# A change to a kernel

A Trainium2 kernel in Tile for eight cores. Each change is traced through the code before it is run; then its result is given, and at the end why.

## The inputs

From the reference program:

~~~python
D_MODEL = 1024
BATCH = 1
SEQ = 1024
DEPTH = 1
N_META = 16
DN_HEAD_DIM = 128
DN_HEADS = D_MODEL // DN_HEAD_DIM
DN_KEY_DIM = DN_HEADS * DN_HEAD_DIM
DN_VAL_DIM = DN_HEADS * DN_HEAD_DIM
QKV_DIM = 2 * DN_KEY_DIM + DN_VAL_DIM
DN_CONV = 4
CHUNK = 64
LEAD_PAD = (-N_META) % CHUNK
POOL_GROUPS = 4
POOL_WINDOWS = (2, 4, 8, 16)
POOL_GROUP_DIM = D_MODEL // 8
POOL_WIDTH = POOL_GROUPS * POOL_GROUP_DIM
POOL_OUT_GROUP = D_MODEL // POOL_GROUPS
N_BRANCHES = 2
SPLIT_SIZES = (QKV_DIM, DN_VAL_DIM, DN_HEADS, DN_HEADS, POOL_WIDTH, N_BRANCHES * D_MODEL)
IN_DIM = QKV_DIM + DN_VAL_DIM + 2 * DN_HEADS + POOL_WIDTH + N_BRANCHES * D_MODEL
D_FF = 256 * ((8 * D_MODEL // 3 + 255) // 256)
FFN_CONV = 3
NORM_EPS = 1e-6
kernel_name = 'hybrid_gdn_pool_meta_block'
_drawn_inputs = setup_float32
def setup_float32(seed: int = 0) -> dict:
    key = jax.random.key(0)
    ks = jax.random.split(key, 16)
    f32 = jnp.float32
    def normal(k, shape, scale):
        return jax.random.normal(k, shape, f32) * scale
    x = normal(ks[0], (BATCH, SEQ, D_MODEL), 1.0)
    meta_tokens = normal(ks[1], (N_META, D_MODEL), 1.0)
    norm_mix = 1.0 + normal(ks[2], (DEPTH, D_MODEL), 0.02)
    w_in = normal(ks[3], (DEPTH, D_MODEL, IN_DIM), D_MODEL ** -0.5)
    conv_qkv = normal(ks[4], (DEPTH, DN_CONV, QKV_DIM), DN_CONV ** -0.5)
    a_log = jnp.log(jax.random.uniform(ks[5], (DEPTH, DN_HEADS), f32, 1.0, 16.0))
    dt = jnp.exp(jax.random.uniform(ks[6], (DEPTH, DN_HEADS), f32, math.log(1e-3), math.log(1e-1)))
    dt_bias = dt + jnp.log(-jnp.expm1(-dt))
    head_norm = 1.0 + normal(ks[7], (DEPTH, DN_HEAD_DIM), 0.02)
    w_pool = normal(ks[8], (DEPTH, POOL_GROUPS, POOL_GROUP_DIM, POOL_OUT_GROUP), POOL_GROUP_DIM ** -0.5)
    pool_scale = 1.0 + normal(ks[9], (DEPTH, D_MODEL), 0.02)
    w_out = normal(ks[10], (DEPTH, D_MODEL, D_MODEL), D_MODEL ** -0.5)
    norm_ffn = 1.0 + normal(ks[11], (DEPTH, D_MODEL), 0.02)
    w_up = normal(ks[12], (DEPTH, D_MODEL, 2 * D_FF), D_MODEL ** -0.5)
    conv_ffn = normal(ks[13], (DEPTH, FFN_CONV, 2 * D_FF), FFN_CONV ** -0.5)
    w_down = normal(ks[14], (DEPTH, D_FF, D_MODEL), D_FF ** -0.5)
    norm_final = 1.0 + normal(ks[15], (D_MODEL,), 0.02)
    return {'x': x, 'meta_tokens': meta_tokens, 'norm_mix': norm_mix, 'w_in': w_in,
            'conv_qkv': conv_qkv, 'a_log': a_log, 'dt_bias': dt_bias, 'head_norm': head_norm,
            'w_pool': w_pool, 'pool_scale': pool_scale, 'w_out': w_out, 'norm_ffn': norm_ffn,
            'w_up': w_up, 'conv_ffn': conv_ffn, 'w_down': w_down, 'norm_final': norm_final}
def setup_float32(seed=0):
    import zlib
    import numpy as np
    out = dict(_drawn_inputs(seed))
    spreads = {}
    factors = {'norm_mix': 3.842,
     'head_norm': 27.535,
     'pool_scale': 22.164,
     'norm_ffn': 15.14,
     'norm_final': 8.173}
    for name, (base, spread) in spreads.items():
        noise = np.random.default_rng([zlib.crc32(name.encode()), seed]).standard_normal(out[name].shape)
        drawn = base * np.exp(spread * noise) if base else spread * noise
        out[name] = __import__('jax').numpy.asarray(drawn.astype(out[name].dtype))
    for name, factor in factors.items():
        out[name] = (out[name] * factor).astype(out[name].dtype)
    return out
def setup_inputs():
    return {k: jnp.asarray(v).astype(jnp.bfloat16) for k, v in setup_float32(0).items()}
~~~

## The kernel

This version passes the check below. Parts that the changes do not touch are left out, as marked.

~~~python
import numpy as np
import ml_dtypes
from concourse import mybir
import concourse.bass as bass
from concourse.libnrt import PhysicalAddress, get_dma_mask_from_physical, logical_to_physical_core_id
BF = mybir.dt.bfloat16
EN = mybir.EngineType
F32 = mybir.dt.float32
U16 = mybir.dt.uint16
ACT = mybir.ActivationFunctionType
ALU = mybir.AluOpType
EPS = 1e-6
# ... lines 13 to 51 left out
def kernel(tc, ins, outs):
    nc = tc.nc
    out = outs[0]
    V, S, T, G = nc.vector, nc.scalar, nc.tensor, nc.gpsimd
    cb_np, triu_np, masks_np, bands_np = _consts()
    cb_d = nc.inline_tensor(cb_np, name="cbf")
# ... lines 58 to 61 left out
    with tc.sbuf_pool(name="cst", bufs=1) as C, tc.sbuf_pool(name="wts", bufs=1) as W, tc.tile_pool(name="dr", bufs=1, space=bass.MemoryType.DRAM) as DR:
        apool = tc.sbuf_pool(name="apool", bufs=1)
        A = apool.__enter__()
# ... lines 65 to 72 left out
        wq = A.tile([128, 8, 384], BF, name="wq")
        def load_x(c):
            nc.sync.dma_start(out=xs[c][:] if c < 4 else xs[c], in_=xv[128 * c:128 * (c + 1), :])
        cbf = C.tile([128, 256], BF, name="cbf")
# ... lines 77 to 80 left out
        wt = A.tile([128, 8, 512], BF, name="wt")
# ... lines 82 to 113 left out
        lm = A.tile([128, 7, 2, 128], U16, name="lm")
        nc.sync.dma_start(out=lm[:].rearrange("p a b c -> p (a b c)"), in_=masks_d[:, :])
        for i, off in enumerate((pid * 128 + 3072, pid * 128 + 4624, pid * 128 + 5648, (pid // 2) * 128 + 4112)):
            nc.sync.dma_start(out=wt[:, :, 128 * i:128 * (i + 1)], in_=win_v[:, :, bass.ds(off, 128)])
        hnb = A.tile([128, 128], BF, name="hnb")
# ... lines 119 to 121 left out
        wp = A.tile([128, 128], BF, name="wp")
        nc.sync.dma_start(out=wp[:], in_=ins["w_pool"][0, 0])
        psb = A.tile([128, 128], BF, name="psb")
# ... lines 125 to 151 left out
        gns = C.tile([128, 28], F32, name="gns")
# ... lines 153 to 155 left out
        xT = A.tile([128, 8, 8, 128], BF, name="xT")
        with tc.psum_pool(name="pb", bufs=3) as PB, tc.psum_pool(name="p1", bufs=1) as P1P, tc.psum_pool(name="p2", bufs=2) as P2P, \
                tc.psum_pool(name="pm", bufs=2) as PM, \
                tc.sbuf_pool(name="wk", bufs=1) as K, tc.sbuf_pool(name="wr", bufs=2) as KR, tc.sbuf_pool(name="sm", bufs=3) as M:
            def big(shape, dt=F32):
                return PB.tile(shape, dt, name="big", tag="big")
            def mm(shape, dt=F32):
                return PM.tile(shape, dt, name="mm", tag="mm")
# ... lines 164 to 180 left out
            def front_dg(c):
                n = 16 if c < 0 else 128
                dgs[c] = KR.tile([128, 128], BF, name="dg")
                V.tensor_scalar(dgs[c][0:n, 0:n], cbf[0:n, 0:n], rstds[c][0:n, :], None, ALU.mult)
            def front_tr(c):
                n, xt = toks(c)
                if c < 0:
                    pxs[c] = [mm([128, 4, n]) for h in range(2)]
                elif c in (0, 2):
                    pxs[c] = [big([128, 4, n]) for h in range(2)]
                else:
                    pxs[c] = [P2P.tile([128, 4, n], F32, name="px", tag="p2") for h in range(2)]
                for k in range(8):
                    T.matmul(pxs[c][k // 4][:, k % 4, :], xt[:, 128 * k:128 * (k + 1)], dgs[c][0:n, 0:n], start=True, stop=True)
            def front_ev(c, eng=(0, 1)):
                for h in range(2):
                    dst = xTm[:, 4 * h:4 * h + 4, 0:16] if c < 0 else xT[:, c, 4 * h:4 * h + 4, :]
                    if eng[h]:
                        S.copy(dst, pxs[c][h][:])
                    else:
                        V.tensor_copy(dst, pxs[c][h][:])
            def front(c):
                front_dg(c)
                front_tr(c)
                front_ev(c)
            GM, G0, G1 = ("m", 16, 1, 0, 8), ("a", 128, 4, 16, 0), ("b", 128, 4, 528, 4)
            qkb = {g[0]: K.tile([128, 3, g[1] * g[2]], BF, name="qkb" + g[0]) for g in (GM, G0, G1)}
            egb, D, DD, qd, kbv, NQ, qs, rk, vq, kbs, kbe, kds, WU, NG = ({} for _ in range(14))
            KQV = (1, 0, 2)
# ... lines 210 to 212 left out
            pps, pgcs, pDs, pcs, ths, sqs, pBs = ({} for _ in range(7))
            def proj_mm(g, i):
                nm, n, m, off, _ = g
# ... lines 216 to 220 left out
                c0 = (off - 16) // 128
# ... lines 222 to 224 left out
            def proj_ev(g, i):
                nm, n, m, off, _ = g
                src = pps[nm, i][:] if nm == "m" else pps[nm, i][:].rearrange("p c t -> p (c t)")
                dst = pre[:, i, 3 + off:3 + off + n * m]
                if i == 0:
                    V.tensor_copy(dst, src)
                else:
                    S.copy(dst, src)
            def proj(g, parts=KQV):
                for i in parts:
                    proj_mm(g, i)
                    proj_ev(g, i)
            def gates_mm(pab, lo, cs):
                for c in cs:
                    for k in range(8):
                        T.matmul(pab[:, c - lo, :], xTm[:, k, :] if c == 8 else xT[:, c, k, :], wab[:, k, :], start=(k == 0), stop=(k == 7))
            def gates_0(pab, lo, hi):
                v = {a: b[:, lo:hi] for a, b in f9.items()}
                V.tensor_scalar(v["x1"], pab[:, :, 0], ea[:, 1:2], None, ALU.add)
                S.activation(v["tb"], pab[:, :, 1], ACT.Tanh, scale=0.5)
                S.activation(v["ab"], v["x1"], ACT.Abs)
                S.activation(v["e"], v["ab"], ACT.Exp, scale=-1.0)
            def gates_1(lo, hi):
                v = {a: b[:, lo:hi] for a, b in f9.items()}
                G.tensor_scalar(v["hb"], v["tb"], 0.25, 0.25, ALU.mult, ALU.add)
                G.tensor_scalar(v["nb"], v["tb"], -0.5, -0.5, ALU.mult, ALU.add)
                V.tensor_scalar(v["y"], v["e"], -0.307, 1.0, ALU.mult, ALU.add)
                V.tensor_tensor(v["y"], v["y"], v["e"], ALU.mult)
                S.activation(v["E"], v["y"], ACT.Exp)
                V.tensor_scalar(v["w"], v["e"], 1.0, None, ALU.add)
                V.tensor_tensor(v["de"], v["w"], v["E"], ALU.add)
                V.reciprocal(v["de"], v["de"])
                V.tensor_tensor(v["nu"], v["w"], v["E"], ALU.subtract)
                V.tensor_tensor(v["nu"], v["nu"], v["de"], ALU.mult)
                V.scalar_tensor_tensor(v["nu"], v["nu"], 2.0, v["y"], ALU.mult, ALU.add)
                V.scalar_tensor_tensor(v["nu"], v["x1"], 0.0, v["nu"], ALU.max, ALU.add)
                V.tensor_tensor(v["g"], v["nu"], nea[:, lo:hi], ALU.mult)
            def gates_2(lo, hi):
                v = {a: b[:, lo:hi] for a, b in f9.items()}
                pgc = mm([128, 2, hi - lo])
                T.matmul(pgc[:, 0], triuf, v["g"], start=True, stop=True)
                T.matmul(pgc[:, 1], ones[:], v["g"], start=True, stop=True)
                V.tensor_copy(e27[:, 0:2, lo:hi], pgc[:])
                V.tensor_scalar(v["ng"], e27[:, 0, lo:hi], -1.0, None, ALU.mult)
            def gates_3(lo, hi):
                V.tensor_tensor(e27[:, 2, lo:hi], e27[:, 1, lo:hi], e27[:, 0, lo:hi], ALU.subtract)
                S.activation(x27[:, :, lo:hi], e27[:, :, lo:hi], ACT.Exp)
            def decay_mm(g):
                nm, n, m, off, gc = g
                p = pDs[nm] = big([128, m, n])
                for j in range(m):
                    T.matmul(p[:, j, :], f9["g"][0:n, gc + j:gc + j + 1].to_broadcast([n, 128]), triuf[0:n, 0:n], start=(j == 0), stop=True, skip_group_check=True)
                egb[nm] = K.tile([128, m, n], BF, name="egb" + nm, tag="egbm" if nm == "m" else "egb")
                S.activation(egb[nm][:], p[:], ACT.Exp)
            def decay_mask(g):
                nm, n, m, off, gc = g
                T.matmul(pDs[nm][0:n], cbf[0:n, 0:n], cbf[0:n, 128:128 + n].unsqueeze(1).to_broadcast([n, m, n]), start=False, stop=True, skip_group_check=True)
                D[nm] = K.tile([128, m, n], BF, name="D" + nm, tag="Dm" if nm == "m" else "D")
            def decay_D(g):
                nm, n, m, off, gc = g
                for j in range(m):
                    S.activation(D[nm][0:n, j, :], pDs[nm][0:n, j, :], ACT.Exp, bias=f9["ng"][0:n, gc + j:gc + j + 1])
            def decay_q(g):
                nm, n, m, off, gc = g
                qd[nm] = K.tile([128, m, n], BF, name="qd" + nm)
                G.tensor_tensor(qd[nm][:], qkb[nm][:, 1, :].rearrange("p (j t) -> p j t", t=n), egb[nm][:], ALU.mult)
            def decay(g):
                decay_mm(g)
                decay_mask(g)
                decay_q(g)
                decay_D(g)
            def conv_mm(g, s):
                nm, n, m, off, gc = g
                N, i = n * m, KQV[s]
                p = pcs[nm, s] = big([128, N])
                for j in range(4):
                    T.matmul(p[:], diag[:, 4 * i + j, :], pre[:, i, off + j:off + j + N], start=(j == 0), stop=(j == 3))
            def conv_th(g, s):
                nm, n, m, off, gc = g
                th = KR.tile([128, n * m], BF, name="th" + nm, tag="thm" if nm == "m" else "th")
                S.activation(th[:], pcs[nm, s][:], ACT.Tanh, scale=0.5)
                V.scalar_tensor_tensor(qkb[nm][:, s, :], th[:], 1.0, pcs[nm, s][:], ALU.add, ALU.mult)
            def conv_sq(g, s):
                nm, n, m, off, gc = g
                q = qkb[nm]
                sqs[nm, s] = KR.tile([128, n * m], BF, name="sq" + nm, tag="sqm" if nm == "m" else "sq")
                if s == 0:
                    rk[nm] = K.tile([128, m], F32, name="rk" + nm)
                    qs[nm] = K.tile([128, 2, m], F32, name="qs" + nm)
                    S.activation(sqs[nm, s][:], q[:, 0, :], ACT.Square)
                else:
                    G.tensor_tensor(sqs[nm, s][:], q[:, 1, :], q[:, 1, :], ALU.mult)
            def conv_ps(g, s):
                nm, n, m, off, gc = g
                ps = mm([128, m])
                for j in range(m):
                    T.matmul(ps[0:n, j:j + 1], sqs[nm, s][:, n * j:n * (j + 1)], onesb[:, 0:1], start=True, stop=True)
                V.tensor_scalar(qs[nm][0:n, s, :], ps[0:n], 4 * EPS, None, ALU.add)
                if s == 0:
                    G.tensor_tensor(rk[nm][0:n], qs[nm][0:n, 0, :], mhalf[0:n, 0:m], ALU.pow)
            def conv(g, s):
                conv_mm(g, s)
                conv_th(g, s)
                if s < 2:
                    conv_sq(g, s)
                    conv_ps(g, s)
            def kk_0(g):
                nm, n, m, off, gc = g
                kbs[nm] = K.tile([128, m], F32, name="kbs" + nm)
                G.tensor_tensor(kbs[nm][0:n], rk[nm][0:n], f9["nb"][0:n, gc:gc + m], ALU.mult)
                DD[nm] = K.tile([128, m, 2, n], BF, name="DD" + nm, tag="DDm" if nm == "m" else "DD")
                V.tensor_tensor(DD[nm][0:n, :, 1, :], D[nm][0:n], rk[nm][0:n].unsqueeze(2).to_broadcast([n, m, n]), ALU.mult)
                NQ[nm] = K.tile([128, m, 3, 128], BF, name="NQ" + nm)
            def kk_1(g):
                nm, n, m, off, gc = g
                pB = big([128, m, n])
                for j in range(m):
                    T.matmul(pB[0:n, j, :], kbs[nm][0:n, j:j + 1].to_broadcast([n, n]), identf[0:n, 0:n], start=(j == 0), stop=True, skip_group_check=True)
                V.tensor_tensor(DD[nm][0:n, :, 0, :], DD[nm][0:n, :, 1, :], pB[0:n], ALU.mult)
            def kk_2(g, j0):
                nm, n, m, off, gc = g
                q = qkb[nm]
                w = min(2, m)
                p = P2P.tile([128, w, 2, n], F32, name="p2", tag="p2")
                for j in range(w):
                    js = slice(n * (j0 + j), n * (j0 + j + 1))
                    T.matmul(p[0:n, j], q[:, 0, js], q[:, 0:2, js], start=True, stop=True)
                V.tensor_tensor(NQ[nm][0:n, j0:j0 + w, 0:2, 0:n], p[0:n], DD[nm][0:n, j0:j0 + w], ALU.mult)
            def kk(g):
                kk_0(g)
                kk_1(g)
                for j0 in range(0, g[2], 2):
                    kk_2(g, j0)
            def kv(g):
                nm, n, m, off, gc = g
                q = qkb[nm]
                kds[nm] = K.tile([128, m], F32, name="kds" + nm)
                G.tensor_tensor(kds[nm][0:n], rk[nm][0:n], x27[0:n, 2, gc:gc + m], ALU.mult)
                kbe[nm] = K.tile([128, m], F32, name="kbe" + nm)
                G.tensor_tensor(kbe[nm][0:n], kbs[nm][0:n], x27[0:n, 0, gc:gc + m], ALU.mult)
                vq[nm] = K.tile([128, m], F32, name="vq" + nm)
                G.tensor_scalar(vq[nm][0:n], qs[nm][0:n, 1, :], 128 * EPS, 0.0, ALU.mult, ALU.add)
                pk = big([128, m, 2, 128], BF)
                for i in range(2):
                    for j in range(m):
                        T.transpose(pk[0:n, j, i, :], q[:, 2 * i, n * j:n * (j + 1)], ident)
                kbv[nm] = K.tile([128, m, 2, 128], BF, name="kbv" + nm)
                V.tensor_tensor(kbv[nm][0:n, :, 0, :], pk[0:n, :, 0, :], kbe[nm][0:n].unsqueeze(2).to_broadcast([n, m, 128]), ALU.mult)
                for j in range(m):
                    S.mul(NQ[nm][0:n, j, 2, :], pk[0:n, j, 0, :], kds[nm][0:n, j:j + 1])
                    S.mul(kbv[nm][0:n, j, 1, :], pk[0:n, j, 1, :], f9["hb"][0:n, gc + j:gc + j + 1])
                WU[nm] = K.tile([128, m, 2, 128], BF, name="WU" + nm)
                NG[nm] = K.tile([128, m, 2, 128], BF, name="NG" + nm)
            TXs = {}
            p1t = P1P.tile([128, 2, 2, 128], F32, name="p1t")
            p1n = [0]
            def inv_init(g, j0, w):
                nm, n = g[0], g[1]
# ... lines 383 to 403 stand in the diff
                    if not last:
                        T.matmul(p2[0:n, j, 0, :], TX[0:n, j, 1, :], P1[0:n, j], start=True, stop=True)
                    T.matmul(p2[0:n, j, 1, :], P1[0:n, j], TX[0:n, j, 1, :], start=True, stop=True)
# ... lines 407 to 413 stand in the diff
                        V.tensor_copy(TX[hi, :, 0, lo], p2[hi, :, 0, lo])
# ... lines 415 to 430 stand in the diff
                    T.matmul(p[:, j, 0, :], ident, qd[nm][:, j0 + j, :], start=False, stop=True, skip_group_check=True)
                S.copy(NG[nm][:, j0:j0 + w], p[:])
            states = {}
            Sfs = {}
            def scan(c):
                g = GM if c < 0 else (G0 if c < 4 else G1)
                nm, n, m, off, gc = g
                j = 0 if c < 0 else c % 4
                pS = mm([128, 128])
                T.matmul(pS[:], NQ[nm][0:n, j, 2, :], WU[nm][0:n, j, 1, :], start=True, stop=(c < 0))
                Sb = K.tile([128, 128], BF, name=f"Sb{c + 1}")
                Sf = KR.tile([128, 128], F32, name="Sf")
                if c < 0:
                    V.tensor_copy(Sb[:], pS[:])
                    V.tensor_copy(Sf[:], pS[:])
                else:
                    T.matmul(pS[:], NG[nm][:, j, 1, :], states[c][:], start=False, stop=True)
                    gt = x27[:, 1, gc + j:gc + j + 1]
                    V.scalar_tensor_tensor(Sb[:], Sfs[c][:], gt, pS[:], ALU.mult, ALU.add)
                    if c < 6:
                        V.scalar_tensor_tensor(Sf[:], Sfs[c][:], gt, pS[:], ALU.mult, ALU.add)
                states[c + 1] = Sb
                Sfs[c + 1] = Sf
            gz, yb, pins = {}, {}, {}
            tts, pTs = {}, {}
            def tok_a(c):
                n = 16 if c < 0 else 128
# ... lines 458 to 463 stand in the diff
                zz = KR.tile([128, 128], BF, name="zz")
                V.scalar_tensor_tensor(zz[0:n, :], tt[0:n, 0:128], 1.0, p[0:n, 0:128], ALU.add, ALU.mult)
                pin = KR.tile([128, 128], BF, name="pin", bufs=4)
                S.copy(pin[0:n, :], p[0:n, 384:512])
                pins[c] = pin
                G.tensor_tensor(zz[0:n, :], zz[0:n, :], hnb[0:n, :], ALU.mult)
                gz[c] = K.tile([128, 128], BF, name=f"gz{c + 1}")
                G.tensor_tensor(gz[c][0:n, :], tt[0:n, 128:256], zz[0:n, :], ALU.mult)
                G.tensor_tensor(gz[c][0:n, :], gz[c][0:n, :], zz[0:n, :], ALU.add)
            def tok_b(c):
                n = 16 if c < 0 else 128
                pin = pins[c]
                pp = mm([128, 128])
                if c < 0:
                    T.matmul(pp[:, 0:n], pin[0:n, :], band[0:16, 384:400], start=True, stop=True)
                else:
                    T.matmul(pp[:], pin[:], band[:, 0:128], start=True, stop=False)
                    if c == 0:
                        T.matmul(pp[:], pins[-1][0:16, :], band[0:16, 256:384], start=False, stop=True)
                    else:
                        T.matmul(pp[:], pins[c - 1][:], band[:, 128:256], start=False, stop=True)
                pTs[c] = KR.tile([128, 128], BF, name="pT")
                S.copy(pTs[c][:, 0:n], pp[:, 0:n])
            def tok_c(c):
                n = 16 if c < 0 else 128
                py = mm([128, 128])
# ... lines 490 to 521 stand in the diff
                if h:
                    S.copy(snd[:, c0 + 1:c0 + 1 + h, 0:2], py[:, 0:h, n - 2:n])
            def gain(w):
                return gns[:, 0:8].unsqueeze(2).to_broadcast([128, 8, w])
            def dummy(x, n):
                p = big([128, 512])
                for i in range(n):
                    T.matmul(p[:], x[:, 0:128], x[:, 512:1024], start=True, stop=True)
            def diags(i):
                G.tensor_tensor(diag[:, 4 * i:4 * i + 4, :], ident.unsqueeze(1).to_broadcast([128, 4, 128]),
                                gns[:, 16 + i:28:3].unsqueeze(2).to_broadcast([128, 4, 128]), ALU.mult)
            ea = K.tile([128, 2], F32, name="ea")
            with tc.manual_schedule(engines={EN.PE, EN.DVE, EN.Activation, EN.Pool}):
                for c in (0, -1, 1, 2, 3):
# ... lines 536 to 539 left out
                front_dg(0)
                front_tr(0)
                front_dg(1)
                front_ev(0, (0, 0))
                dummy(xs[0], 2)
                front_tr(1)
                pg = mm([128, 28], BF)
                T.transpose(pg[:], gn[:], cbf[0:28, 0:28])
                front_dg(2)
                front_ev(1, (1, 1))
                dummy(xs[0], 2)
                front_tr(2)
                V.tensor_copy(gns[:], pg[:])
                front_dg(3)
                front_ev(2, (1, 1))
                front_dg(-1)
                dummy(xs[0], 1)
                front_tr(3)
                V.tensor_tensor(wq[:, :, 128:256], wq[:, :, 128:256], gain(128), ALU.mult)
                G.tensor_tensor(wab[:], wab[:], gain(2), ALU.mult)
                G.tensor_copy(ea[:, 1:2], adt[:, 1:2])
                diags(1)
                diags(0)
                front_tr(-1)
                front_ev(3)
                pab = mm([128, 4, 2])
                gates_mm(pab, 0, range(4))
                S.activation(ea[:, 0:1], adt[:, 0:1], ACT.Exp)
                front_ev(-1, (1, 1))
                proj_mm(G0, 1)
                gates_0(pab, 0, 4)
                V.tensor_tensor(wq[:, :, 0:128], wq[:, :, 0:128], gain(128), ALU.mult)
                G.tensor_scalar(ea[:, 0:1], ea[:, 0:1], -1.0, 0.0, ALU.mult, ALU.add)
                G.tensor_scalar(nea[:], trf[:, 128:137], ea[:, 0:1], 0.0, ALU.mult, ALU.add)
                gates_1(0, 4)
                G.tensor_tensor(wq[:, :, 256:384], wq[:, :, 256:384], gain(128), ALU.mult)
                proj_mm(GM, 1)
                proj_ev(G0, 1)
                proj_ev(GM, 1)
                front_sq(4)
                proj_mm(G0, 0)
                proj_mm(GM, 0)
                proj_ev(GM, 0)
                gates_2(0, 4)
                proj_ev(G0, 0)
# ... lines 585 to 588 left out
                front_dg(4)
                inv_init(G0, 0, 2)
                inv_init(G0, 2, 2)
                conv_mm(G0, 0)
                conv_th(G0, 0)
                front_tr(4)
                conv_mm(G0, 1)
                conv_sq(G0, 0)
                front_dg(5)
                front_ev(4, (0, 1))
                conv_ps(G0, 0)
                conv_th(G0, 1)
                decay_mm(G0)
                front_tr(5)
                decay_mask(G0)
                decay_D(G0)
                front_ev(5, (0, 0))
                kk_0(G0)
                conv_sq(G0, 1)
                kk_1(G0)
                decay_q(G0)
                kk_2(G0, 0)
                kk_2(G0, 2)
                proj_mm(G0, 2)
                front_sq(6)
                front_rs(6)
                front_sq(7)
                front_rs(7)
                proj_ev(G0, 2)
                inv_init(G1, 0, 2)
# ... lines 619 to 718 stand in the diff
                V.tensor_copy(cfs[:, j, :], pc[:])
        apool.__exit__(None, None, None)
        V.tensor_scalar(warm[:], snd[:, 7, 129:130], 0.0, 1.0, ALU.mult, ALU.add)
        S.activation(warm[:], warm[:], ACT.Sqrt)
        with tc.collective(replica_groups=GROUPS, shared_outs=[rcv[:]], sems=1) as cc:
            inc = cc.remote_dma_broadcast_einops(rcv[:], snd[:], remote_sem=cc.sems[0], rearrange="R p S f -> S p R f")
            cc.wait_inc(cc.sems[0], inc, acquire=[rcv[:]])
        with tc.psum_pool(name="ph", bufs=2) as PH, tc.psum_pool(name="pu", bufs=4) as PU, tc.psum_pool(name="pd", bufs=1) as PD, \
                tc.sbuf_pool(name="wb", bufs=1, reuse_waits="tile") as B, tc.sbuf_pool(name="wf", bufs=4, reuse_waits="tile") as F:
            wd = B.tile([128, NF, 1024], BF, name="wd")
            wd_v = ins["w_down"][0].rearrange("(k p) e -> p k e", p=128)
            for j in range(NRES, 11):
                wu.append(B.tile([128, 8, 2, 256], BF, name=f"wu{j}"))
            for j in range(11):
                G.tensor_copy(wd[0:1, 2 * j, 0:1], rcv[0:1, 0, 0:1])
                nc.sync.dma_start(out=wd[:, 2 * j:2 * j + 2, :], in_=wd_v[:, 2 * j:2 * j + 2, :])
                if 3 <= j < 3 + 11 - NRES:
                    jj = NRES + j - 3
                    G.tensor_copy(wu[jj][0:1, 0, :, 0:1], rcv[0:1, 0, 0:2].unsqueeze(2))
# ... lines 738 to 748 left out
            for t in range(8):
                ph = PH.tile([128, 130], F32, name="ph")
                T.matmul(ph[:, 2:130], xo[:, 128 * t:128 * (t + 1)], ident, start=True, stop=False, skip_group_check=True)
                T.matmul(ph[:, 0:2], xh[:, 128 * t:128 * (t + 1)], cbf[0:2, 0:2], start=False, stop=False, skip_group_check=True)
                for r in range(8):
                    T.matmul(ph[:], wo[:, r, 128 * t:128 * (t + 1)], rcv[:, r, :], start=False, stop=(r == 7), skip_group_check=True)
                S.copy(hT[:, t, :], ph[:])
                V.tensor_tensor(hq[:, t, :], hT[:, t, :], hT[:, t, :], ALU.mult)
                V.tensor_scalar(hg[:, t, :], hT[:, t, :], gns[:, 8 + t:9 + t], None, ALU.mult)
# ... lines 758 to 761 left out
            S.activation(rms[:], pss[:], ACT.Sqrt, scale=1.0 / 1024, bias=epsc[:])
            S.activation(warm[:], rms[:, 0:1], ACT.Silu)
            rsb = B.tile([128, 130], BF, name="rsb")
            with nc.allow_low_precision(reason="the scale multiplies bf16 activations"):
# ... lines 766 to 774 left out
            for f in range(NF):
                cv = []
                for h in range(2):
# ... lines 778 to 782 left out
                    S.mul(t0[:], pu[:, 0:128], cfs[:, 0, ft:ft + 1])
                    t1 = F.tile([128, 128], F32, name=f"t1{h}")
                    V.scalar_tensor_tensor(t1[:], pu[:, 1:129], cfs[:, 1, ft:ft + 1], t0[:], ALU.mult, ALU.add)
                    t2 = F.tile([128, 128], BF, name=f"t2{h}")
                    V.scalar_tensor_tensor(t2[:], pu[:, 2:130], cfs[:, 2, ft:ft + 1], t1[:], ALU.mult, ALU.add)
                    cv.append(t2)
                sg = F.tile([128, 128], BF, name="sg")
                S.activation(sg[:], cv[0][:], ACT.Silu)
# ... lines 791 to 797 left out
            for h in range(2):
                hs = slice(512 * h, 512 * (h + 1))
                ho = slice(512 * (1 - h), 512 * (2 - h))
                S.activation(junk[:, hs], pd[:, hs], ACT.Square, scale=1.0 / 32, accum_out=sf[:, h:h + 1])
                V.tensor_tensor(pdn[:, ho], pd[:, ho], nfin[:, ho], ALU.mult)
            G.tensor_scalar(sf[:, 2:3], sf[:, 0:1], sf[:, 1:2], EPS, ALU.add, ALU.add)
            G.tensor_tensor(sf[:, 3:4], sf[:, 2:3], mhalf[:, 0:1], ALU.pow)
            fin = [B.tile([128, 512], BF, name=f"fin{h}") for h in range(2)]
            V.tensor_scalar(fin[0][:], pdn[:, 0:512], sf[:, 3:4], None, ALU.mult)
            S.mul(fin[1][:], pdn[:, 512:1024], sf[:, 3:4])
            ga = [B.tile([128, 8, 512], BF, name=f"ga{h}") for h in range(2)]
            for h in range(2):
                G.tensor_copy(ga[h][0:1, 0, 0:1], uT[0:1, 7, 0:1])
                G.memset(ga[h][:], 0.0)
# ... lines 812 to 825 left out
~~~

## The check

Each version is built for the chip and then run in the instruction-level simulator with its race detector on. The run must end, and the outputs must be finite and agree with the reference within bounds. A version can fail by a data race, a semaphore race, a deadlock, NaN or inf, wrong values, a read of memory that it has not written, or a refusal by the build. The simulator fills memory that was never written with NaN and refuses most reads of bytes that still belong to an earlier tile. Tile gives a tile its slot at its first write; tiles of one tag take their slots in the order in which the code first writes them, while other ready work may be reordered; a deadlock over slots is found when the kernel is built.

## Change 1, to the kernel above

~~~diff
--- before.py
+++ after.py
@@ -383,21 +383,28 @@
                 TX = K.tile([128, w, 2, n], BF, name=f"TX{nm}{j0}")
                 TXs[nm, j0] = TX
                 G.tensor_copy(TX[0:n], cbf[0:n, 0:n].unsqueeze(1).unsqueeze(1).to_broadcast([n, w, 2, n]))
-            def inv_level(g, j0, w, l, L):
+            P1s = {}
+            def inv_1(g, j0, l):
                 nm, n = g[0], g[1]
+                w = min(2, g[2])
                 TX, nq = TXs[nm, j0], NQ[nm]
                 p1 = p1t[:, p1n[0] % 2, 0:w, 0:n]
                 p1n[0] += 1
                 for j in range(w):
                     T.matmul(p1[0:n, j], nq[0:n, j0 + j, 0, 0:n], cbf[0:n, 0:n] if l == 0 else TX[0:n, j, 0, :], start=True, stop=True)
-                def msk(i):
-                    return lm[0:n, l, i, 0:n].unsqueeze(1).to_broadcast([n, w, n])
                 if l == 0:
+                    def msk(i):
+                        return lm[0:n, l, i, 0:n].unsqueeze(1).to_broadcast([n, w, n])
                     V.copy_predicated(TX[0:n, :, 0, :], msk(0), p1[0:n])
                     V.copy_predicated(TX[0:n, :, 1, :], msk(1), nq[0:n, j0:j0 + w, 0, 0:n])
                     return
                 P1 = KR.tile([128, w, n], BF, name="P1" + nm, tag="P1m" if nm == "m" else "P1", bufs=3)
                 S.copy(P1[0:n], p1[0:n])
+                P1s[nm, j0] = P1
+            def inv_2(g, j0, l):
+                nm, n = g[0], g[1]
+                w, L = min(2, g[2]), 7 if n == 128 else 4
+                TX, P1 = TXs[nm, j0], P1s[nm, j0]
                 p2 = P2P.tile([128, w, 2, n], F32, name="p2", tag="p2")
                 last = l == L - 1
                 for j in range(w):
@@ -407,7 +414,7 @@
                 if last and n == 128:
                     S.copy(TX[0:64, :, 1, 64:128], p2[0:64, :, 1, 64:128])
                 elif last:
-                    V.copy_predicated(TX[0:n, :, 1, :], msk(1), p2[0:n, :, 1, :])
+                    V.copy_predicated(TX[0:n, :, 1, :], lm[0:n, l, 1, 0:n].unsqueeze(1).to_broadcast([n, w, n]), p2[0:n, :, 1, :])
                 elif l == 5:
                     for b in (0, 64):
                         lo, hi = slice(b, b + 32), slice(b + 32, b + 64)
@@ -415,16 +422,16 @@
                         S.copy(TX[lo, :, 1, hi], p2[lo, :, 1, hi])
                 else:
                     V.copy_predicated(TX[0:n], lm[0:n, l, :, 0:n].unsqueeze(1).to_broadcast([n, w, 2, n]), p2[0:n])
-            def wung(g, j0, w):
-                nm, n, m, off, gc = g
+            def wung_w(g, j0):
+                nm, n, w = g[0], g[1], min(2, g[2])
                 TX = TXs[nm, j0]
-                p = P2P.tile([128, w, 2, 128], F32, name="p2", tag="p2")
+                p = big([128, w, 2, 128])
                 for j in range(w):
                     T.matmul(p[0:n, j], TX[0:n, j, 1, :], kbv[nm][0:n, j0 + j], start=True, stop=True)
                 S.copy(WU[nm][0:n, j0:j0 + w], p[0:n])
-                if nm == "m":
-                    return
-                p = P2P.tile([128, w, 2, 128], F32, name="p2", tag="p2")
+            def wung_n(g, j0):
+                nm, n, w = g[0], g[1], 2
+                p = big([128, w, 2, 128])
                 for j in range(w):
                     wj = WU[nm][0:n, j0 + j, 0, :]
                     T.matmul(p[:, j], wj, NQ[nm][0:n, j0 + j, 1:3, :], start=True, stop=False, skip_group_check=True)
@@ -458,6 +465,8 @@
                 p = big([128, 512])
                 for k in range(8):
                     T.matmul(p[0:n, :], xTm[:, k, 0:16] if c < 0 else xT[:, c, k, :], wt[:, k, :], start=(k == 0), stop=(k == 7))
+                    if k < 7:
+                        yield
                 tt = KR.tile([128, 384], BF, name="tt", bufs=3)
                 tts[c] = tt
                 S.activation(tt[0:n, :], p[0:n, 0:384], ACT.Tanh, scale=0.5)
@@ -490,32 +499,36 @@
                 T.matmul(py[0:n, :], pTs[c][:, 0:n], wp[:], start=True, stop=True)
                 yb[c] = K.tile([128, 128], BF, name=f"yb{c + 1}")
                 V.scalar_tensor_tensor(yb[c][0:n, :], tts[c][0:n, 256:384], 1.0, py[0:n, :], ALU.add, ALU.mult)
-            def outp(cs):
+            OP = {}
+            def outp_o(cs):
                 g = GM if cs[0] < 0 else (G0 if cs[0] < 4 else G1)
                 nm, n, m, off, gc = g
-                j0 = max(cs[0], 0) % 4
                 w = len(cs)
                 po = big([128, w, 128])
                 so = M.tile([128, w], F32, name="so", tag=f"so{w}")
-                for i, c in enumerate(cs):
-                    j = j0 + i
-                    T.matmul(po[0:n, i, :], NQ[nm][0:n, j, 1, 0:n], WU[nm][0:n, j, 1, :], start=True, stop=(c < 0))
+                for j, c in enumerate(cs):
+                    T.matmul(po[0:n, j, :], NQ[nm][0:n, j, 1, 0:n], WU[nm][0:n, j, 1, :], start=True, stop=(c < 0))
                     if c >= 0:
-                        T.matmul(po[0:n, i, :], NG[nm][:, j, 0, :], states[c][:], start=False, stop=True)
+                        T.matmul(po[0:n, j, :], NG[nm][:, j, 0, :], states[c][:], start=False, stop=True)
                     osq = KR.tile([128, 128], BF, name="osq")
-                    S.activation(osq[0:n, :], po[0:n, i, :], ACT.Square, scale=128 ** -0.5, accum_out=so[0:n, i:i + 1])
+                    S.activation(osq[0:n, :], po[0:n, j, :], ACT.Square, scale=128 ** -0.5, accum_out=so[0:n, j:j + 1])
                 vo = M.tile([128, w], F32, name="vo", tag=f"vo{w}")
-                G.tensor_tensor(vo[0:n, :], so[0:n, :], vq[nm][0:n, j0:j0 + w], ALU.add)
+                G.tensor_tensor(vo[0:n, :], so[0:n, :], vq[nm][0:n, 0:w], ALU.add)
                 ro = M.tile([128, w], F32, name="ro", tag=f"ro{w}")
                 G.tensor_tensor(ro[0:n, :], vo[0:n, :], mhalf[0:n, 0:w], ALU.pow)
-                ya = K.tile([128, w, 128], BF, name="ya", tag=f"ya{w}", bufs=1 + (w == 1))
-                for i, c in enumerate(cs):
-                    V.scalar_tensor_tensor(ya[0:n, i, :], po[0:n, i, :], ro[0:n, i:i + 1], gz[c][0:n, :], ALU.mult, ALU.mult)
-                py = big([128, w, 128])
+                ya = K.tile([128, w, 128], BF, name="ya", tag=f"ya{w}")
+                for j, c in enumerate(cs):
+                    OP[c] = (po[0:n, j, :], ro[0:n, j:j + 1], ya[0:n, j, :])
+            def outp_y(cs):
+                for c in cs:
+                    n = 16 if c < 0 else 128
+                    V.scalar_tensor_tensor(OP[c][2], OP[c][0], OP[c][1], gz[c][0:n, :], ALU.mult, ALU.mult)
+            def outp_t(cs):
+                n, w, c0 = (16 if cs[0] < 0 else 128), len(cs), cs[0]
+                py = P2P.tile([128, w, 128], F32, name="py", tag="p2")
                 for i, c in enumerate(cs):
                     T.matmul(py[:, i, 0:n], yb[c][0:n, :], cbf[0:n, 0:n], start=True, stop=False)
-                    T.matmul(py[:, i, 0:n], ya[0:n, i, :], cbf[0:n, 0:n], start=False, stop=True)
-                c0 = cs[0]
+                    T.matmul(py[:, i, 0:n], OP[c][2], cbf[0:n, 0:n], start=False, stop=True)
                 if c0 >= 0:
                     S.copy(snd[:, c0:c0 + w, 2:130], py[:])
                 h = w if c0 + w < 8 else w - 1
@@ -619,100 +632,195 @@
                 inv_init(G1, 2, 2)
                 inv_init(GM, 0, 1)
             gates_3(0, 4)
-            conv_ps(G0, 1)
-            proj(GM, (2,))
-            conv(G0, 2)
-            front(6)
-            front(7)
-            pab = mm([128, 5, 2])
-            gates_mm(pab, 4, range(4, 9))
-            def inv(g, l):
-                if g[0] == "m":
-                    inv_level(g, 0, 1, l, 4)
-                else:
-                    inv_level(g, 0, 2, l, 7)
-                    inv_level(g, 2, 2, l, 7)
-            def tok_step(i):
+            def each(fn, *args):
+                fn(*args)
+                yield
+            def second():
+                conv_ps(G0, 1)
+                proj(GM, (2,))
+                yield
+                pab = mm([128, 5, 2])
+                for c in (6, 7):
+                    front_dg(c)
+                    front_tr(c)
+                    yield
+                    if c == 6:
+                        conv_mm(G0, 2)
+                        yield
+                        yield
+                        yield
+                        conv_th(G0, 2)
+                    front_ev(c, (0, 1))
+                for c in (4, 5, 6, 7, 8):
+                    gates_mm(pab, 4, (c,))
+                    if c == 6:
+                        yield
+                yield
+                gates_0(pab, 4, 9)
+                gates_1(4, 9)
+                yield from proj_it(1)
+                yield from proj_it(0)
+                gates_2(4, 9)
+                gates_3(4, 9)
+                for s in range(3):
+                    conv_mm(GM, s)
+                    conv_th(GM, s)
+                yield
+                yield from conv_it(0)
+                conv_sq(G1, 0)
+                decay_mm(G1)
+                yield
+                yield
+                yield
+                yield from conv_it(1)
+                conv_ps(G1, 0)
+                yield
+                yield from proj_it(2)
+                decay_mask(G1)
+                decay_D(G1)
+                yield
+                kk_0(G1)
+                conv_sq(G1, 1)
+                kk_1(G1)
+                yield
+                yield
+                yield
+                decay_q(G1)
+                yield from conv_it(2)
+                kk_2(G1, 0)
+                yield
+                kk_2(G1, 2)
+                yield
+                for s in range(2):
+                    conv_sq(GM, s)
+                    conv_ps(GM, s)
+                conv_ps(G1, 1)
+                yield
+                decay(GM)
+                yield
+                kk(GM)
+            def proj_it(i):
+                c0 = 4
+                p = pps["b", i] = big([128, 4, 128])
+                for k in range(8):
+                    T.matmul(p[:], wq[:, k, 128 * i:128 * (i + 1)], xT[:, c0:c0 + 4, k, :], start=(k == 0), stop=(k == 7))
+                    yield
+                proj_ev(G1, i)
+            def conv_it(s):
+                conv_mm(G1, s)
+                yield
+                yield
+                yield
+                yield
+                conv_th(G1, s)
+            def tok_it(i):
                 if i <= 7:
-                    tok_a(i)
+                    yield from tok_a(i)
+                    yield
                 if -1 <= i - 1 <= 7:
                     tok_b(i - 1)
+                    yield
                 if -1 <= i - 2:
                     tok_c(i - 2)
-            inv(G0, 0)
-            proj(G1, (1,))
-            gates_0(pab, 4, 9)
-            gates_1(4, 9)
-            gates_2(4, 9)
-            gates_3(4, 9)
-            inv(G0, 1)
-            proj(G1, (0,))
-            conv(G1, 0)
-            inv(G0, 2)
-            proj(G1, (2,))
-            gnw = K.tile([128, 8], F32, name="gnw")
-            V.tensor_copy(gnw[0:1, 0:1], NQ["a"][0:1, 3, 1, 0:1])
-            V.tensor_copy(gnw[:], gns[:, 0:8])
-            for k in range(8):
-                V.tensor_scalar(wt[:, k, :], wt[:, k, :], gnw[:, k:k + 1], None, ALU.mult)
-            conv(G1, 1)
-            for i in range(3):
-                conv(GM, i)
-            inv(G0, 3)
-            decay(G1)
-            conv(G1, 2)
-            kk(G1)
-            inv(G0, 4)
-            decay(GM)
-            kk(GM)
-            inv(G1, 0)
-            G.tensor_scalar(hnb[:], hnb[:], 0.25, 0.0, ALU.mult, ALU.add)
-            G.tensor_tensor(wp[:], wp[:], psb[:], ALU.mult)
-            G.tensor_scalar(wp[:], wp[:], 0.5, 0.0, ALU.mult, ALU.add)
-            tok_step(-1)
-            inv(GM, 0)
-            kv(G0)
-            inv(G0, 5)
-            inv(G1, 1)
-            inv(GM, 1)
-            kv(GM)
-            tok_step(0)
-            inv(G0, 6)
-            inv(G1, 2)
-            inv(GM, 2)
-            wung(G0, 0, 2)
-            kv(G1)
-            inv(G1, 3)
-            inv(GM, 3)
-            wung(GM, 0, 1)
-            wung(G0, 2, 2)
-            tok_step(1)
-            scan(-1)
-            inv(G1, 4)
-            scan(0)
-            tok_step(2)
-            scan(1)
-            inv(G1, 5)
-            scan(2)
-            tok_step(3)
-            scan(3)
-            inv(G1, 6)
-            outp([-1])
-            wung(G1, 0, 2)
-            tok_step(4)
-            scan(4)
-            wung(G1, 2, 2)
-            tok_step(5)
-            scan(5)
-            outp([0, 1, 2, 3])
-            tok_step(6)
-            scan(6)
-            tok_step(7)
-            outp([4, 5])
-            tok_step(8)
-            tok_step(9)
-            outp([6])
-            outp([7])
+            def rest():
+                yield from each(kv, G0)
+                yield
+                yield
+                yield
+                yield from each(kv, GM)
+                yield from tok_it(-1)
+                yield from each(kv, G1)
+                yield
+                yield
+                yield
+                wung_w(G0, 0)
+                yield
+                wung_w(G0, 2)
+                yield
+                yield from tok_it(0)
+                wung_n(G0, 0)
+                yield
+                wung_n(G0, 2)
+                yield
+                for i in range(1, 10):
+                    yield from tok_it(i)
+            def meta():
+                inv_1(GM, 0, 0)
+                yield
+                for l in range(1, 4):
+                    inv_1(GM, 0, l)
+                    yield
+                    inv_2(GM, 0, l)
+                    yield
+                wung_w(GM, 0)
+                yield
+                for c in range(-1, 4):
+                    scan(c)
+                    yield
+            with tc.manual_schedule(engines={EN.PE}):
+                bulk = second()
+                def fill(k):
+                    for _ in range(k):
+                        next(bulk, None)
+                def pair(fn, g, *a):
+                    fn(g, 0, *a)
+                    fn(g, 2, *a)
+                gnw = K.tile([128, 8], F32, name="gnw")
+                for l in range(7):
+                    pair(inv_1, G0, l)
+                    if l == 2:
+                        G.tensor_copy(gnw[0:1, 0:1], TXs["a", 2][0:1, 1, 1, 0:1])
+                        G.tensor_copy(gnw[:], gns[:, 0:8])
+                        for k in range(8):
+                            G.tensor_scalar(wt[:, k, :], wt[:, k, :], gnw[:, k:k + 1], 0.0, ALU.mult, ALU.add)
+                        G.tensor_scalar(hnb[:], hnb[:], 0.25, 0.0, ALU.mult, ALU.add)
+                        G.tensor_tensor(wp[:], wp[:], psb[:], ALU.mult)
+                        G.tensor_scalar(wp[:], wp[:], 0.5, 0.0, ALU.mult, ALU.add)
+                    if l > 0:
+                        fill(3)
+                        pair(inv_2, G0, l)
+                    fill(5)
+                for _ in bulk:
+                    pass
+                bulk = rest()
+                chain = meta()
+                for l in range(7):
+                    pair(inv_1, G1, l)
+                    next(chain, None)
+                    if l > 0:
+                        fill(3)
+                        pair(inv_2, G1, l)
+                        next(chain, None)
+                    fill(5)
+                pair(wung_w, G1)
+                next(chain, None)
+                fill(4)
+                pair(wung_n, G1)
+                for _ in chain:
+                    fill(4)
+                fill(2)
+                outp_o([-1])
+                scan(4)
+                outp_y([-1])
+                fill(4)
+                scan(5)
+                outp_o([0, 1, 2, 3])
+                fill(4)
+                scan(6)
+                outp_t([-1])
+                fill(6)
+                outp_y([0, 1, 2, 3])
+                outp_o([4, 5, 6, 7])
+                fill(6)
+                outp_t([0, 1, 2, 3])
+                for _ in bulk:
+                    pass
+                outp_y([4, 5])
+                outp_t([4, 5])
+                outp_y([6])
+                outp_t([6])
+                outp_y([7])
+                outp_t([7])
             for j in range(3):
                 pc = mm([128, 44], BF)
                 T.transpose(pc[:], cf[:, j, :], cbf[0:44, 0:44])
~~~

### Trace

1. Hunks in order.
- `inv_level` becomes `inv_1` (p1t halves, tag P1) and `inv_2` (tag p2, TX), joined by dict `P1s`.
- `wung` becomes `wung_w` and `wung_n`; their PSUM tile moves from tag p2 (2 slots) to tag big (3 slots).
- `tok_a` becomes a generator with 7 yields, holding one big tile across them.
- `outp` becomes `outp_o` (big), `outp_y` (DVE) and `outp_t` (p2), joined by dict `OP`; `ya` loses its second slot for w=1, and tag `ya2` goes.
- The driver becomes generators `second`, `rest` and `meta`, woven under `manual_schedule(engines={EN.PE})`; the `wt` scaling moves from DVE to Pool.

2. PSUM space. Three big, two p2, two mm and one p1t make eight banks, each tile at most 2 KiB: `big([128, w, 2, 128])` with w=2 is 512 fp32. The Trainium skill gives eight banks of 2 KiB per partition. SBUF does not grow.

3. `inv_1`/`inv_2`. Does `inv_2` see the right P1? `P1s[nm, j0]` is set by `inv_1` at the same level, and each pair runs (0, then 2) before its `inv_2` pair. Tag P1 has 3 slots. At level l+1, j0=0 takes the free slot and j0=2 needs one read by `inv_2(l)`, already earlier on PE. The removed `msk(1)` equals `lm[0:n, l, 1, 0:n]`, written out in `inv_2`. `L` is 7 for n=128 and 4 for n=16, as before. Level 0 returns without P1, and no caller runs `inv_2` at level 0. GM's extra `p1n` increment shifts the half used, but both halves lie in one tile whose accesses are tracked.

4. First loop. Yields of `second` are numbered. At l=0 `fill(5)` reaches 5: `conv_ps(G0, 1)`, `proj(GM)`, `front_tr(6)` (both p2 slots) and `conv_mm(G0, 2)`. At l=1 `fill(3)` reaches 8: `conv_th(G0, 2)`, `front_ev(6)`, `front_tr(7)`, `front_ev(7)`, gates 4 to 8. Only then does `inv_2(G0, 1)` ask for p2. Its slots are freed by `front_ev(7)`, DVE and ACT work that needs no later matmul. No cycle there.

5. Middle trips. `proj_it(1)` spans 9–16, `proj_it(0)` 17–24. At 25 the gates and GM convolutions are done; `conv_it(0)` takes 26–29. `decay_mm(G1)` sits before 30, `conv_it(1)` is 33–36, `conv_ps(G1, 0)` precedes 37, `proj_it(2)` is 38–45, and `decay_mask`/`decay_D` precede 46.
Does the long-held `pDs["b"]` starve tag big? It holds one slot from 30 to 46. `conv_it(1)` and `proj_it(2)` use the other two and are drained by `conv_th` and `proj_ev`. The mask's `start=False` lands on bits set by `decay_mm`, with no other tile in that bank. One-slot tags `egb`, `D` and `DD` pass to G1 after `decay_q(G0)`, `kk_0(G0)` and `kk_2(G0, 2)`, all earlier.

6. Operands in `second`. `conv_it(0)` reads `pre` index 1, after `proj_it(1)`; `conv_it(1)` index 0, after `proj_it(0)`; `conv_it(2)` index 2, after `proj_it(2)`. Columns 528–530 come from G0's `dst`, which ends at 531. `kk_0(G1)` needs `rk["b"]` from `conv_ps(G1, 0)`, done by 37. `kk_2(G1)` needs q slot 1, done by 37, and DD from `kk_1`, by 47. Tag sq (2 slots): `sqs["b", 0]` reuses the slot freed by `conv_ps(G0, 0)`, `sqs["b", 1]` that freed by `conv_ps(G0, 1)`. `for _ in bulk` then drains everything including `kk(GM)`.

7. Pool scaling. `gnw[0:1, 0:1]` is copied from `TXs["a", 2][0:1, 1, 1, 0:1]`, initialised by `inv_init`; then all of `gnw` is overwritten from `gns`. The `wt` scaling takes `gnw[:, k:k + 1]` as F32 pointer scalar, all in SBUF. The skill bars GpSimd from PSUM, and warns that consecutive Pool instructions are no barrier between cores. The first copy writes partition 0, within the partitions of the same core, and each scaling reads its own partitions. `wt`, `hnb` and `wp` are scaled once, before the first `tok_a`.

8. Second loop, Python names. Yields of `rest`: `kv(G0)` 1, `kv(GM)` 5, `tok_it(-1)` 6–13, `kv(G1)` 14, `wung_w(G0)` 18 and 19, `tok_it(0)` 20–28, `wung_n(G0)` 29 and 30, then `tok_it(i)` nine yields each: i=1 31–39, 2 40–48, 3 49–57, 4 58–66, 5 67–75, 6 76–84, 7 85–93. Fill totals: 5 after l=0, 13, 21, 29 after l=3, 37, 45, 53 after l=6.
Chain calls: #1 level 0, #2–#7 levels 1 to 3, #8 `wung_w(GM)` at total 29 (kv(GM) at 5), #9 `scan(-1)` at 32, #10 `scan(0)` at 37 (`NG["a"]` at 30), #11–#13 `scan(1..3)`. The generator has 13 yields, so #14 ends it before `scan(4)`.

9. Output phase. Total 59 at `outp_o([-1])`; gz[-1] exists since 13. 67 before `outp_t([-1])`; `tok_c(-1)` runs on resuming after 39. 73 before `outp_y([0, 1, 2, 3])`; gz[3] exists by 56. 79 before `outp_t([0, 1, 2, 3])`; does yb[3] exist? `tok_c(3)` runs on the resume that reaches 76, so yes. `outp_o([4, 5, 6, 7])` follows `scan(6)`, which sets `states[7]`; it needs `NG["b"]`, traced by `pair(wung_n, G1)`.

10. Big slots late. At 53 `tok_a(3)` holds one; two `wung_w(G1)` tiles take the others and leave by `S.copy`, then `fill(4)` ends `tok_a(3)`. At 59 `tok_a(4)` holds one, po[-1] a second; `outp_y([-1])` frees the latter without later PE work. po[0..3] comes at 63 and `tok_a(5)` at 67. `outp_o([4, 5, 6, 7])` at 73 uses the slot of `tok_a(4)` or po[-1], both released. From there po[4..7] lives until `outp_y([7])`, which needs `tok_a(7)`. That is the possible cycle: `tok_a(6)` and `tok_a(7)` must find slots. Two remain: po[0..3], freed by `outp_y([0, 1, 2, 3])` whose gz are done, and that of `tok_a(5)`. No cycle.

11. `ya4` has one slot. The second tile is made in `outp_o([4, 5, 6, 7])` but first written in `outp_y([4, 5])`, after `outp_t([0, 1, 2, 3])` read the first. A slot is taken at first write, so this closes. Each `OP[c][2]` slice is written before its `outp_t`. Tags tt (3), pin (4), pT (2) and Sf (2) keep distances 2, 1, 1 and 1.

12. Accumulation and writes. `tok_a` and `proj_it` groups stay open over yields, each alone in its bank, so no foreign `start=True` clears their bits. `outp_o` closes group j before starting j+1. `outp_t([4, 5])` writes snd 4–5 and halo 5–6, [6] halo 7, [7] h=0: the old coverage. `outp_y` has one PSUM tensor input, po, as the skill requires.

13. Weighing. No step reached a failure. The riskiest new access is po[4..7], held in a three-slot tag while PE, in fixed order, still owes `tok_a(6)` and `tok_a(7)`; `outp_y([0, 1, 2, 3])`, ahead of `outp_o([4, 5, 6, 7])`, closes it by freeing the earlier po. The remainder is lines left out (216–224, 585–588). The forecast is a pass.

Verdict before the run: it passes the check (chance of passing: 87 in 100).

### Result

The version passed the check.

## Why change 1 passed

A near version read memory that it had not written, or went out of bounds:

~~~text
concourse.bass_interp.WorkerFailure: Worker process crashed during simulation: 1 (exit code 1), 2 (exit code 1), 3 (exit code 1), 4 (exit code 1), 5 (exit code 1), 6 (exit code 1), 7 (exit code 1), 8 (exit code 1)
Worker 1 raised RuntimeError: Attempt to read data for sbuf tensor NGa_1085 (id: 167) accessed memory that's uninitialized
(The other workers' errors are in this exception's `raised`, and on stderr.)
~~~

From that version to this one:

~~~diff
--- before.py
+++ after.py
@@ -734,15 +734,14 @@
                 yield
                 yield
+                wung_w(G0, 0)
+                yield
+                wung_w(G0, 2)
+                yield
                 yield from tok_it(0)
-                wung_w(G0, 0)
-                yield
-                wung_w(G0, 2)
-                yield
-                yield from tok_it(1)
                 wung_n(G0, 0)
                 yield
                 wung_n(G0, 2)
                 yield
-                for i in range(2, 10):
+                for i in range(1, 10):
                     yield from tok_it(i)
             def meta():
~~~

The place most easily broken is the read of `NG[nm][:, j, 1, :]` in `scan(0)`. `NG["a"]` is written by the `S.copy(NG[nm][:, j0:j0 + w], p[:])` that ends `wung_n`. Writer and reader come from two generators that only the counts in `fill` and `next(chain, None)` keep in step. `scan(0)` is the tenth call of `chain`, made once `rest` has been advanced 37 times.

Here `wung_w(G0, …)` takes yields 18 and 19, `tok_it(0)` 20 to 28, and `wung_n(G0, 0)` and `wung_n(G0, 2)` 29 and 30, so both writes are issued ahead of the read.

In the near version `tok_it(0)` took 18 to 26, the two `wung_w` 27 and 28, and `tok_it(1)` 29 to 37, leaving `wung_n` at 38 and 39. `scan(0)` came one step too early. The message names tensor `NGa_1085` as uninitialized; it does not name the reader, but `scan(0)` is the only read of `NG["a"]` issued before a write of it, since `scan(1)` runs at 40 and `outp_o([0, 1, 2, 3])` at 63.

The deciding rule comes from the code and the message: a read's dependency on its writer is drawn only if the write was issued earlier, so a read issued first finds bytes that its writer has not written.

The trace in hindsight. The forecast was right. Step 8 decided it: its counts, `scan(0)` at 37 and `NG["a"]` at 30, recount correctly and hold the near version's fault. Step 13 instead names `po[4..7]` as the riskiest access; that slot question also closes as step 10 says.

Step 11 is false in one figure: "pin (4), pT (2) and Sf (2) keep distances 2, 1, 1 and 1". `tok_b(c)` reads `pins[c - 1]` after `tok_a(c + 1)` has made its `pin`, so pin's distance is 2, still inside four slots.

Step 13 leaves lines 216–224 and 585–588 open as not printed; the pass settles them for the simulator. Chip behaviour is not run.

To carry over. When a change weaves generators by counted `next` calls, number the yields of each and check that every buffer's writer is issued before its first reader in another generator, as `wung_n` is before `scan(0)`.
